# A change to a kernel

A Trainium2 kernel in raw Bass. Each change is traced through the code before it is run; then its result is given, and at the end why.

## The inputs

From the reference program:

~~~python
D_MODEL = 1024
BATCH = 1
SEQ = 128
DEPTH = 2
DEC_BATCH = 1
DEC_SEQ = 128
PAST_LEN = 128
GRID_W = 64
HEAD_DIM = 64
A_HEADS = 6
A_KV_HEADS = 2
A_GROUP = A_HEADS // A_KV_HEADS
WINDOW = 128
B_HEADS = 4
B_DK = 64
B_DV = 64
CHUNK = 64
F_BIAS = 3.0
C_HEADS = 6
C_Q_RANK = 256
C_KV_RANK = 128
C_NOPE = 64
C_ROPE = 32
C_QK = C_NOPE + C_ROPE
C_V = 64
A_Q = A_HEADS * HEAD_DIM
A_KV = A_KV_HEADS * HEAD_DIM
B_QK = B_HEADS * B_DK
B_V = B_HEADS * B_DV
C_OUT = C_HEADS * C_V
D_MIX = A_Q + B_V + C_OUT
IN_SIZES = (A_Q, A_KV, A_KV, B_QK, B_QK, B_V, B_V, 4 * B_HEADS, C_Q_RANK, C_KV_RANK, C_ROPE)
IN_SPLITS = tuple(sum(IN_SIZES[:i + 1]) for i in range(len(IN_SIZES) - 1))
D_IN = sum(IN_SIZES)
D_FF = 2816
N_EXPERTS = 8
TOP_K = 2
D_FF_EXPERT = 3584
N_DENSE = (DEPTH + 1) // 2
N_MOE = DEPTH // 2
Q_BLOCK = 128
ROPE_THETA = 10000.0
EPS = 1e-6
NEG_INF = -1e30
kernel_name = 'hybrid_diffusion_swa_mlstm_mla_step'
~~~

The reference program's inputs, by name, type and shape:

~~~text
x_prompt: float32 [1, 128, 1024]
x_sample: float32 [1, 128, 1024]
c: float32 [1, 1024]
cache_swa_k: float32 [1, 2, 128, 2, 64]
cache_swa_v: float32 [1, 2, 128, 2, 64]
cache_mla_ckv: float32 [1, 2, 128, 128]
cache_mla_krope: float32 [1, 2, 128, 32]
state_mlstm_C: float32 [1, 2, 2, 4, 64, 64]
state_mlstm_n: float32 [1, 2, 2, 4, 64]
state_mlstm_m: float32 [1, 2, 2, 4]
c_ctx: float32 [1024]
ada_w: float32 [2, 1024, 6144]
ada_b: float32 [2, 6144]
norm1_g: float32 [2, 1024]
norm2_g: float32 [2, 1024]
w_in: float32 [2, 1024, 2096]
a_qn_g: float32 [2, 64]
a_kn_g: float32 [2, 64]
a_sink: float32 [2, 6]
b_gate_b: float32 [2, 16]
b_hn_g: float32 [2, 64]
c_qa_g: float32 [2, 256]
c_kva_g: float32 [2, 128]
c_wuq: float32 [2, 256, 576]
c_wukv: float32 [2, 128, 768]
c_qn_g: float32 [2, 96]
c_kn_g: float32 [2, 96]
w_out: float32 [2, 1024, 1024]
ffn_w1: float32 [1, 1024, 2816]
ffn_w3: float32 [1, 1024, 2816]
ffn_w2: float32 [1, 2816, 1024]
moe_router: float32 [1, 1024, 8]
moe_w1: float32 [1, 8, 1024, 3584]
moe_w3: float32 [1, 8, 1024, 3584]
moe_w2: float32 [1, 8, 3584, 1024]
~~~

## The kernel

This version passes the check below. Parts that the changes do not touch are left out, as marked.

~~~python
import concourse.bass as bass
from concourse import mybir
from contextlib import ExitStack
import numpy as np
D = 1024
TOK = 128
DEPTH = 2
KD = D // 128
HD = 64
A_H, A_KV, A_G = 6, 2, 3
B_H = 4
C_H, C_NOPE, C_ROPE, C_V = 6, 64, 32, 64
# ... lines 13 to 19 left out
IN_CUTS = [0, 420, 840, 1260, 1680, D_IN]
FF = 256
# ... lines 22 to 26 left out
SLOT, N_SLOT = 2048, 7
# ... lines 28 to 71 left out
def build_program(nc, I, O):
# ... lines 73 to 75 left out
    with ctx:
        def sb(name, shape, dt=f32):
            return ctx.enter_context(nc.sbuf_tensor(name, shape, dt))
        def sem(name):
            return ctx.enter_context(nc.semaphore(name))
# ... lines 81 to 83 left out
        xnT = sb("xnT", [128, 2, KD, TOK])
# ... lines 85 to 95 left out
        modT = sb("modT", [128, 4, KD, 2])
        modS = sb("modS", [128, 2, KD, 2])
        cT32 = sb("cT32", [128, KD, 32])
        ngT = sb("ngT", [128, 4 * KD])
# ... lines 100 to 107 left out
        bias = sb("bias", [128, 2, 512])
        modrow = sb("modrow", [128, 2, 512])
# ... lines 110 to 115 left out
        PS = ctx.enter_context(nc.psum_tensor("PS", [128, 8, 512], f32))
        def K(name, rows=128):
# ... lines 118 to 124 left out
        def bank(b, n=512, parts=128, a=0):
            return PS[0:parts, b, a:a + n]
# ... lines 127 to 132 left out
        SQ, QK, QKT, VC = 0, 1728, 3456, 5760
# ... lines 134 to 159 left out
        a_hi = parts[:, 0:SLOT].rearrange("p (k t) -> p k t", k=KD)
        a_lo = parts[:, SLOT:2 * SLOT].rearrange("p (k t) -> p k t", k=KD)
# ... lines 162 to 170 left out
        xe_hi = parts[:, 6 * SLOT:6 * SLOT + 1024].rearrange("p (k t) -> p k t", k=KD)
        xe_lo = parts[:, 6 * SLOT + 1024:7 * SLOT].rearrange("p (k t) -> p k t", k=KD)
# ... lines 173 to 188 left out
        def slot(n, words=SLOT):
            return ring[:, n % N_SLOT, 0:words]
        loads = []
        def add(words, src, **dims):
            n = len(loads)
            dst = slot(n, words).rearrange("p (a c) -> p a c", **dims)
            loads.append((dst, [(dst, src)]))
            return n
        def add_up(f, half):
            n = len(loads)
            dst = slot(n).rearrange("p (a c) -> p a c", a=4)
            pair = [(dst[:, :, FF * i:FF * i + FF], rows(I[w][0], 4 * half, 4 * half + 4, FF * f, FF * f + FF))
                    for i, w in enumerate(("ffn_w1", "ffn_w3"))]
            loads.append((dst, pair))
            return n
        def rows(w, k0, k1, c0, c1):
            return w[128 * k0:128 * k1, c0:c1].rearrange("(k p) c -> p k c", p=128)
        EARLY = 1
        N_ADA = 6
        first = {}
        def ada_load(g, k):
            l, c = g // 3, 2048 * (g % 3)
            first["ada", g, k] = add(2048, rows(I["ada_w"][l], k, k + 1, c, c + 2048), a=1)
        def in_load(l, s, n, half):
            c0, c1 = IN_CUTS[n:n + 2]
            first["in", l, s, n, half] = add(4 * (c1 - c0), rows(I["w_in"][l], 4 * half, 4 * half + 4, c0, c1), a=4)
        def out_load(l, s, i):
            n, half = i // 2, i % 2
            first["out", l, s, i] = add(2048, rows(I["w_out"][l], 4 * half, 4 * half + 4, 512 * n, 512 * n + 512), a=4)
        def up_q_load(l, s):
# ... lines 219 to 230 stand in the diff
                i = at_piece[token] = at_piece.get(token, -1) + 1
                if token == "i1":
                    in_load(l, 1, i // 2, i % 2)
                elif token == "a":
                    if i % 9 < KD:
                        ada_load(g_ada, i % 9)
# ... lines 237 to 246 left out
                if token == "A1" and i == 0:
                    g_after_1.append(g_ada)
            early_of.append(g_ada)
            assert at_piece["i1"] == 9 and at_piece["o0"] == 4 and at_piece["a"] % 9 == 8
            assert [at_piece[x] for x in ("A0", "A1", "B0", "B1", "C0", "C1")] == [3, 3, 4, 4, 6, 6]
            assert [at_piece[x] for x in ("t0", "t1", "n1", "g1", "l1", "c1")] == [2, 2, 0, 0, 0, 0] and at_piece["r0"] == 1
            for i in range(4):
                out_load(l, 1, i)
            if l == 0:
                def w2_load(f):
                    first["w2", f] = add(2048, rows(I["ffn_w2"][0], 2 * f, 2 * f + 2, 0, D), a=2)
                for f in range(N_FF):
                    first["up", f, 0] = add_up(f, 0)
                    first["up", f, 1] = add_up(f, 1)
# ... lines 261 to 263 left out
        W0 = len(loads)
        assert g_ada == N_ADA and early_of[0] == 3 + EARLY
        split_loads = list(range(first["up", 0, 0], first["w2", N_FF - 1] + 1))
# ... lines 267 to 270 left out
        for i, n in enumerate(split_loads):
            hi_part[n], lo_part[n] = f_hi(i), f_lo(i)
            hi_after[n] = split_loads[i - N_HI] if i >= N_HI else first["out", 0, 0, 3]
            lo_after[n] = split_loads[i - 2] if i >= 2 else None
        filled, full_at = [0] * N_SLOT, []
# ... lines 276 to 284 stand in the diff
        for f in range(N_FE):
            expert_order += [(kind, f, i) for kind in ("w1", "w3") for i in range(PIECES[f])]
            if f:
                expert_order += [("w2", f - 1, i) for i in range(PIECES[f - 1])]
        expert_order += [("w2", N_FE - 1, i) for i in range(PIECES[N_FE - 1])]
# ... lines 290 to 293 left out
        slot_full = [sem(f"slot_full{i}") for i in range(N_SLOT)]
        slot_used = sem("slot_used")
# ... lines 296 to 299 left out
        adab_in = [sem(f"adab_in{i}") for i in range(2)]
        out_sem = [sem("out_sem0"), sem("out_sem1")]
        state_out = [sem("state_out0"), sem("state_out1")]
        y_out, mod_put, gate_in = sem("y_out"), sem("mod_put"), sem("gate_in")
        zero_put, xe_put, xe_in, y_put = sem("zero_put"), sem("xe_put"), sem("xe_in"), sem("y_put")
# ... lines 305 to 311 stand in the diff
                 "cn_ready", "TC", "TC_ready", "C_mm", "C_heads", "C_headsx", "C_sq", "qkC_ready", "TC1", "TC1_a",
                 "TC1_d", "TC2", "TC2_a", "SC", "nmC", "PC", "PTC", "PTC_a", "PTC_d", "OC", "oC",
                 "absf_ready", "log_ready", "lf_ready", "bc_T", "u_ready", "qkB_T", "uT_S", "run_ready", "M_mm",
                 "Earg_ready", "E_ready", "last_mm", "WT_ready", "ws_arg", "ws_ready", "kw_ready", "num_mm",
                 "state_copied", "num_read", "o_T", "oT_a", "oT_d",
# ... lines 317 to 320 left out
        Q = {n: sem(n) for n in names}
        def summed(eng, n, it=None):
            eng.wait_ge(slot_used, n + 1 if it is None else it * PER_EXPERT + (n + 1))
        block = ctx.enter_context(nc.Block())
        @block.sync
        def _(sp):
            for n, (_, pieces) in enumerate(loads):
# ... lines 328 to 330 left out
                elif m >= 0:
                    sp.wait_ge(slot_used, m + 1)
                for dst, src in pieces:
                    sp.dma_start(dst, src).then_inc(slot_full[n % N_SLOT], 16)
            def expert_loads(e, it):
                for j, (kind, f, i) in enumerate(expert_order):
                    n = W0 + j
                    if kind == "w2":
                        r0 = FE * f + 256 * i
                        src = I["moe_w2"][0][bass.ds(e, 1), r0:r0 + 256, :]
                    else:
                        k = D // PIECES[f]
                        src = I["moe_" + kind][0][bass.ds(e, 1), k * i:k * i + k, FE * f:FE * f + WIDE[f]]
                    src = src.rearrange("e (k p) c -> p (e k) c", p=128)
                    dst = slot(n).rearrange("p (a c) -> p a c", a=src.shape[1])
                    if j < N_SLOT:
                        sp.wait_ge(slot_used, n - N_SLOT + 1)
                    sp.wait_ge(split_done, it * PER_EXPERT + (N_SPLIT + j - N_SLOT + 1))
                    sp.dma_start(dst, src).then_inc(slot_full[n % N_SLOT], 16)
# ... lines 350 to 354 left out
            for j in range(AHEAD):
                n = W0 + j
                sp.wait_ge(split_done, passes * (N_EXP * PER_EXPERT) + (N_SPLIT + j - N_SLOT + 1))
                sp.dma_start(slot(n, 16), I["moe_w1"][0][0, 0:128, 0:16]).then_inc(slot_full[n % N_SLOT], 16)
            sp.wait_ge(y_out, 32)
            for l in range(DEPTH):
                sp.wait_ge(out_sem[l], 16 * 4)
                sp.wait_ge(state_out[l], 16 * 3)
        N_FIRST = 5
        N_SMALL = len(GAIN) + 4 + 2 * 2 * 2 + 1
        @block.gpsimd
        def _(pool):
            pool.wait_ge(slot_full[2], 16)
            for l in range(DEPTH):
                def load(dst, src, **how):
                    pool.dma_start(dst, src, **how).then_inc(small_in[l], 16)
                for name in GAIN:
                    if name == "m0":
                        src = I["state_mlstm_m"][0:1, l, :, :].rearrange("a d h -> a (d h)")
                    else:
                        src = I[name][l:l + 1, :]
                    load(G(l, name), src.broadcast_to([128, src.shape[1]]))
                load(ctx_k[:, l, :], I["cache_swa_k"][0, l].rearrange("t g d -> t (g d)"))
                load(ctx_v[:, l, :], I["cache_swa_v"][0, l].rearrange("t g d -> t (g d)"))
                load(ctx_ckv[:, l, :], I["cache_mla_ckv"][0, l])
                load(ctx_kr[:, l, :], I["cache_mla_krope"][0, l])
                for par in range(2):
                    for d in range(2):
                        dst = C0n0[64 * par:64 * par + 64, l, d, :, :]
                        load(dst[:, :, 0:HD], I["state_mlstm_C"][0, l, d, par:B_H:2].rearrange("h k v -> k h v"))
                        load(dst[:, :, HD:HD + 1],
                             I["state_mlstm_n"][0, l, d, par:B_H:2].rearrange("h (k o) -> k h o", o=1),
                             allow_slow_non_contiguous=True)
                load(m0row[:, 1 + l:2 + l], I["state_mlstm_m"][0, l].rearrange("d (h o) -> (d h) o", o=1))
            load(router[:, :, :], I["moe_router"][0].rearrange("(k p) e -> p k e", p=128))
            for l in range(DEPTH):
                u = 2 * l
                def store(dst, src, s=out_sem[l], **how):
                    pool.dma_start(dst, src, **how).then_inc(s, 16)
                pool.wait_ge(Q["h_ready"], 10 * l + 5)
# ... lines 395 to 408 left out
                for j in range(2):
                    g = 3 * l + 1 + j
                    pool.wait_ge(Q["modrow_ready"], g + 1)
                    for s in range(2):
                        pool.dma_start(MOD[l, j, s, :].rearrange("(j c) -> j c", j=4), modrow[s:128:32, g % 2, :]).then_inc(mod_put, 16)
                    pool.wait_ge(mod_put, 32 * (2 * l + j + 1))
                    for s in range(2):
                        pool.dma_start(gate[:, s, j, :], MOD[l, j, s:s + 1, D * j:D * j + D].broadcast_to([128, D])).then_inc(gate_in, 16)
# ... lines 417 to 440 left out
            for s in range(2):
                for j, dst in enumerate((o, xr)):
                    pool.indirect_dma_start(dst[:, s, :], None, XY.rearrange("b p c -> (b p) c"),
# ... lines 444 to 448 left out
        def _(pe):
            mm, tr = nc.tensor.matmul, nc.tensor.transpose
            def wait(name, v):
                pe.wait_ge(Q[name], v)
            def weights(n):
                pe.wait_ge(slot_full[n % N_SLOT], full_at[n])
                return loads[n][0]
            def split_weights(n):
                pe.wait_ge(split_done, split_at[n] + 1)
                k = loads[n][0].shape[1]
                return [w.rearrange("p (a c) -> p a c", a=k) for w in (hi_part[n], lo_part[n])]
            def mm3(out, s_hi, s_lo, m_hi, m_lo, start, stop):
                mm(out, s_hi, m_hi, start=start, stop=False)
                mm(out, s_hi, m_lo, start=False, stop=False)
                return mm(out, s_lo, m_hi, start=False, stop=stop)
            def T(out, src):
                k = src.shape[0]
                return tr(out, src, ident[0:k, 0:k])
            pe.wait_ge(first_in, 16 * N_FIRST)
            T(bank(0, 2 * KD), crow[:, :])
            T(bank(1, 4 * KD), ngrow[:, :]).then_inc(setup_T, 1)
            pe.wait_ge(c_ready, 1)
            def rows_of(g, k):
                if k == 0 and g:
                    wait("modrow_ready", g)
                w = weights(first["ada", g, k])
                for c in range(4):
                    last = mm(PS[32 * c:32 * c + 32, ada_banks(g)[0], :], cT32[:, k, :], w[:, 0, 512 * c:512 * c + 512],
                              start=(k == 0), stop=(k == KD - 1))
                last.then_inc(slot_used, 1)
            def columns_of(g):
                wait("modrow_ready", g + 1)
                if g:
                    wait("turned_out", g)
                for c in range(4):
                    last = T(bank(ada_banks(g)[1], 128, a=128 * c), modrow[:, g % 2, 128 * c:128 * c + 128])
                last.then_inc(Q["turned"], 1)
            def chunks(g):
                while True:
                    if g == g_after_1[g > early_of[0]]:
                        wait("oC", 2 * (g >= early_of[0]) + 1)
                    for k in range(KD):
                        rows_of(g, k)
                        yield
# ... lines 493 to 505 stand in the diff
                    last = T(bank(4 * s + k // 4, 128, a=128 * (k % 4)), xr[:, s, 128 * k:128 * k + 128])
                last.then_inc(Q["xr_T"], 1)
            def norm_done(l, j, s):
                wait("xnT_a", 4 * l + 2 * j + s + 1)
# ... lines 510 to 516 stand in the diff
                        wait("h_ready", 10 * l + 5 * s + n - 1)
# ... lines 518 to 524 stand in the diff
            def scores_softmax_out(l, s, X, qT, kT, v, n_kt):
                u = 2 * l + s
                b0 = 4 * s
                for hi in range(6):
                    for kt in range(n_kt):
                        a = (hi % 3 * n_kt + kt) * 128
                        last = mm(bank(b0 + hi // 3 * 2 + a // 512, 128, a=a % 512), qT(hi), kT(hi, kt),
# ... lines 532 to 536 left out
                for i in range(6 * n_kt):
                    last = T(bank(b0 + i // 4, 128, a=128 * (i % 4)), p[:, 128 * i:128 * i + 128])
# ... lines 539 to 543 left out
                for hi in range(6):
                    for kt in range(n_kt):
                        i = hi * n_kt + kt
                        last = mm(bank(b0 + 3, HD, a=HD * hi), pT[:, 128 * i:128 * i + 128], v(hi, kt),
# ... lines 548 to 550 left out
            def group_A(l, s):
                u = 2 * l + s
                wait("qkA_ready", u + 1)
                wait("h_ready", 10 * l + 5 * s + 5)
                if s == 1:
                    wait("turned_out", g_after_1[l])
                qk = R(s, QK + 512 * s, 512)
                b0 = 4 * s
                for r in range(3):
                    T(bank(b0, 128, a=128 * r), qk[:, 128 * r:128 * r + 128])
                if s == 0:
                    last = T(bank(b0, 128, a=384), ka_out[:, :])
                else:
                    T(bank(b0, 128, a=384), qk[:, 384:512])
                    last = T(bank(b0 + 1, 128), ctx_k[:, l, :])
# ... lines 566 to 580 left out
            def group_B(l, s):
# ... lines 582 to 585 left out
                mm(bank(b0, 4), K("s_le_t"), lf[:, 0:4], start=True, stop=True)
                mm(bank(b0, 4, a=4), K("s_ge_t"), lf[:, 4:8], start=True, stop=True)
                for i in range(2):
                    T(bank(b0 + 1, 128, a=128 * i), h[:, s, BQ + 128 * i:BQ + 128 * i + 128])
                for i in range(2):
                    last = T(bank(b0 + 1, 128, a=256 + 128 * i), R(s, KS, 256)[:, 128 * i:128 * i + 128])
# ... lines 592 to 595 left out
                T(bank(b0 + 2, 128, parts=8), c_(s, "u"))
# ... lines 597 to 614 left out
                if s == 0:
# ... lines 616 to 619 left out
                    mm(out[:, :, 4:8], to_all(ident[:, 0:1]), m16[:, :, 4:8], start=True, stop=True).then_inc(Q["last_mm"], 1)
# ... lines 621 to 641 left out
            def group_C(l, s):
# ... lines 643 to 665 left out
                last.then_inc(slot_used, 1)
                for n in range(2):
                    last = mm(bank(b0 + 2 + n, 384), t[:, 256:384], ukv[:, 0, 384 * n:384 * n + 384], start=True, stop=True)
                last.then_inc(slot_used if s == 0 else Q["C_mm"], 1)
                yield
                if s == 1:
# ... lines 672 to 675 left out
                    last.then_inc(slot_used, 1)
# ... lines 677 to 699 left out
            def out_proj(l, s):
# ... lines 701 to 707 left out
                if s == 1:
                    wait("turned_out", early_of[l])
                t = oT(s)
                for i in range(4):
# ... lines 712 to 717 left out
                    last.then_inc(slot_used, 1)
# ... lines 719 to 726 left out
            def dense_ffn():
                def up(f, half, s):
# ... lines 729 to 735 left out
                    if s == 1:
                        last.then_inc(slot_used, 1)
# ... lines 738 to 745 left out
                def down(f):
# ... lines 747 to 757 left out
                    last.then_inc(slot_used, 1)
# ... lines 759 to 774 left out
            def routing():
# ... lines 776 to 790 left out
                mm(bank(3, 8, a=16), ones, sel[1], start=False, stop=True).then_inc(Q["pos_mm"], 1)
            def experts():
# ... lines 793 to 800 left out
                def take():
                    for half in range(2):
                        for k in range(4):
                            a = 512 * half + 128 * k
                            last = T(bank(2 + half, 128, a=128 * k), xr[:, 0, a:a + 128])
# ... lines 806 to 812 left out
                with pe.Fori(0, passes) as p:
                    with pe.Fori(0, N_EXP) as e:
# ... lines 815 to 821 left out
                        def up(kind, f):
# ... lines 823 to 825 left out
                            per = KD // PIECES[f]
                            for i in range(PIECES[f]):
# ... lines 828 to 830 left out
                                for k in range(per):
                                    kk = per * i + k
                                    for n in range(WIDE[f] // 512):
                                        cols = slice(512 * n, 512 * n + 512)
                                        last = mm3(bank(b + n), xe_hi[:, kk, :], xe_lo[:, kk, :], hi[:, k, cols], lo[:, k, cols],
                                                   kk == 0, kk == KD - 1)
                                last.then_inc(slot_used, 1)
                        def turn(f):
# ... lines 839 to 841 left out
                            for c in range(WIDE[f] // 128):
                                last = T(bank(6 + c // 4, 128, a=128 * (c % 4)), hid_e[:, 128 * c:128 * c + 128])
                            last.then_inc(Q["e_T"], 1)
                        def down(f, pieces):
# ... lines 846 to 850 left out
                            for i in pieces:
                                hi, lo = expert_weights(("w2", f, i), 2)
                                for n in range(2):
                                    for c in range(2):
                                        a = 128 * (2 * i + c)
                                        cols = slice(512 * n, 512 * n + 512)
# ... lines 857 to 859 left out
                                last.then_inc(slot_used, 1)
# ... lines 861 to 871 left out
                        take()
                        down(N_FE - 1, range(PIECES[N_FE - 1]))
            modulation()
            ada = chunks(EARLY)
            for l in range(DEPTH):
# ... lines 877 to 885 stand in the diff
                next(out1)
                next(out1)
                norm_T(l, 1, 0)
                next(out1)
                next(out1)
                if l == 0:
                    dense_ffn()
                else:
                    norm_T(l, 1, 1)
# ... lines 895 to 899 left out
        def _(act):
            A = nc.scalar.activation
            chain = [0]
            def wait(name, v):
                act.wait_ge(Q[name], v)
# ... lines 905 to 908 left out
            for dst, src, s in ((crow[0:KD, :], I["c_ctx"].rearrange("(k p) -> k p", p=128), first_in),
                                (crow[KD:2 * KD, :], I["c"].rearrange("a (k p) -> (a k) p", p=128), first_in),
                                (cst[:, :], I["consts"], first_in),
                                (ngrow[0:2 * KD, :], I["norm1_g"].rearrange("l (k p) -> (l k) p", p=128), first_in),
                                (ngrow[2 * KD:4 * KD, :], I["norm2_g"].rearrange("l (k p) -> (l k) p", p=128), first_in),
# ... lines 914 to 919 stand in the diff
                for s in range(2):
                    act.dma_start(bias[s:128:32, g % 2, :], I["ada_b"][l, c:c + 2048].rearrange("(j c) -> j c", j=4))\
                        .then_inc(adab_in[g % 2], 16)
            def c_parts():
                act.wait_ge(setup_T, 1)
                act.wait_ge(zeros_ready, 3)
                A(cT32[:, :, 0:2], bank(0, 2 * KD).rearrange("p (s k) -> p k s", s=2), ACT.Silu).then_inc(c_ready, 1)
            def split_hi(n):
                act.wait_ge(slot_full[n % N_SLOT], full_at[n])
                act.wait_ge(slot_used, hi_after[n] + 1)
                A(hi_part[n], slot(n), ACT.Copy).then_inc(hi_ready, 1)
            def chunks(g):
                while True:
                    for _ in range(KD):
                        yield
                    if g + 2 < N_ADA:
                        load_bias(g + 2)
                    g += 1
                    yield
            def modulation():
                c_parts()
                load_bias(0)
# ... lines 942 to 949 stand in the diff
                    wait("x_done", nu - 1)
                elif nu == 0:
                    act.wait_ge(x_in, 32)
                A(xr[:, s, :], x[:, s, :], ACT.Square, accum_out=c_(s, "ssq")).then_inc(Q["ssq_ready"], 1)
# ... lines 954 to 960 stand in the diff
                last.then_inc(Q["xnT_a"], 1)
                if nu in (2, 3):
                    wait("xnT_a", nu + 1)
                    wait("o_T", 2)
                    act.wait_ge(out_sem[0], 16 * 4)
                    act.wait_ge(state_out[0], 16 * 3)
                    A(a_hi[:, 0:4, 128 * s:128 * s + 128], xnT[:, s, 0:4, :], ACT.Copy).then_inc(Q["xs_hi"], 1)
            def in_proj(l, s):
                for n in range(5):
# ... lines 970 to 976 stand in the diff
                wait("nm" + X, u + 1)
                p = R(s, SQ, 6 * n_kt * 128)
                w = 128 * n_kt
                for hi in range(6):
                    last = A(p[:, w * hi:w * hi + w], banks(4 * s + hi // 3 * 2, 3 * w)[:, w * (hi % 3):w * (hi % 3) + w], ACT.Exp,
                             bias=c_(s, "nm")[:, hi:hi + 1], scale=scale, accum_out=c_(s, "ls")[:, hi:hi + 1])
# ... lines 983 to 988 left out
                A(R(s, QK, n), banks(4 * s, n), ACT.Copy).then_inc(Q["PT" + X + "_a"], 1)
                yield
                yield
            def group_A(l, s):
# ... lines 993 to 995 left out
                A(R(s, QKT, n), banks(4 * s, n), ACT.Copy).then_inc(Q["TA_ready"], 1)
                yield
                yield from softmax(l, s, "A", HD ** -0.5, 1 + s)
            def gates_B(l, s):
# ... lines 1000 to 1002 left out
                A(expl, expl, ACT.Ln, bias=1.0).then_inc(Q["log_ready"], 1)
            def group_B(l, s):
                u = 2 * l + s
                wait("bc_T", u + 1)
                A(R(s, QKT, 512), bank(4 * s + 1), ACT.Copy).then_inc(Q["qkB_T"], 1)
# ... lines 1008 to 1020 left out
                if s == 0:
                    wait("num_mm", u + 1)
                    st = R(0, ST, 520, 64)
                    A(st[:, 0:260], bank(3, 260, 64), ACT.Copy)
                    A(st[:, 260:520], bank(0, 260, 64), ACT.Copy).then_inc(Q["state_copied"], 1)
                yield
            def group_C(l, s):
# ... lines 1028 to 1030 left out
                A(R(s, QKT, 384 + 128 * s), bank(b0 + 3, 384 + 128 * s), ACT.Copy).then_inc(Q["TC_ready"], 1)
                yield
                if s == 0:
                    summed(act, first["ukv", l, 0])
# ... lines 1035 to 1037 left out
                def halves(b, n):
                    return PS[:, b:b + 2, 0:n]
                A(R(s, QK, 576).rearrange("p (a n) -> p a n", a=2), halves(b0, 288), ACT.Copy)
                def kv(set_):
                    src = halves(b0 + 2, 384).rearrange("p a (h d) -> p a h d", h=3)
                    dst = heads[:, 6 + 6 * set_:12 + 6 * set_, 0:C_NOPE].rearrange("p (a h) d -> p a h d", a=2)
                    A(dst, src[:, :, :, 0:C_NOPE], ACT.Copy)
                    dst = R(s, VC + 384 * set_, 384).rearrange("p (a h d) -> p a h d", a=2, h=3)
# ... lines 1046 to 1060 left out
                A(R(s, QKT, 1024, 96), banks(b0, 1024, 96), ACT.Copy).then_inc(Q["TC1_a"], 1)
                yield
                if s == 1:
                    wait("TC2", l + 1)
                    A(R(s, QKT + 2048, 256, 96), bank(b0, 256, 96), ACT.Copy).then_inc(Q["TC2_a"], 1)
                yield from softmax(l, s, "C", C_QK ** -0.5, 1 + s)
            def out_proj(l, s):
                wait("o_T", 2 * l + s + 1)
                A(oT(s)[:, 0:512], bank(4 * s), ACT.Copy).then_inc(Q["oT_a"], 1)
# ... lines 1070 to 1084 left out
            def dense_ffn():
                act.wait_ge(zeros_ready, 4)
                for f in range(N_FF):
                    for b in range(3 * f, min(3 * f + 3, 2 * N_EXP + 1)):
                        act.dma_start(XY[b].rearrange("p (a c) -> p a c", a=8),
                                      zeros[:, :].unsqueeze(1).broadcast_to([128, 8, 128])).then_inc(zero_put, 16)
# ... lines 1091 to 1105 left out
                    if f + 2 < N_FF:
                        split_hi(first["up", f + 2, 0])
            def routing():
# ... lines 1109 to 1111 left out
                for s in range(2):
                    wait("xn_T", s + 1)
                    A(xr[:, s, 0:512], bank(4 * s), ACT.Copy).then_inc(Q["xn_a"], 1)
            def expert_hi(it, j, first=False):
                n = W0 + j
                act.wait_ge(slot_full[n % N_SLOT], it * FULL_PER_EXPERT + (filled[n % N_SLOT] + 16 * (j // N_SLOT + 1)))
                if not first:
                    act.wait_ge(slot_used, it * PER_EXPERT + (n - N_HI + 1))
                A(w_hi(j), slot(n), ACT.Copy).then_inc(hi_ready, 1)
            def expert_x(it):
                for half in range(2):
                    act.wait_ge(Q["gather_mm"], it * 2 + (half + 1))
                    A(xe_hi[:, 4 * half:4 * half + 4, :].rearrange("p k t -> p (k t)"), bank(2 + half), ACT.Copy)\
                        .then_inc(Q["xe_hi"], 1)
            def experts():
# ... lines 1127 to 1130 left out
                with act.Fori(0, passes) as p:
                    with act.Fori(0, N_EXP) as e:
# ... lines 1133 to 1135 left out
                        def turned(f):
                            wait_it("e_T", N_FE, f + 1)
                            if f:
                                summed(act, W0 + expert_at["w2", f - 1, min(PIECES[f], PIECES[f - 1]) - 1], it)
                            A(t_hi[:, 0:WIDE[f]], banks(6, WIDE[f]), ACT.Copy).then_inc(Q["e_hT_hi"], 1)
                        def silu(f):
                            summed(act, W0 + expert_at["w1", f, PIECES[f] - 1], it)
# ... lines 1143 to 1145 left out
                        for j, (kind, f, i) in list(enumerate(expert_order))[AHEAD:]:
                            if j == PER_EXPERT - 1:
                                turned(N_FE - 1)
                            expert_hi(it, j)
                            if j == AHEAD + 2:
                                act.wait_ge(slot_used, it * PER_EXPERT + W0)
                                act.wait_ge(y_put, it * 16 + 16)
                                A(y_e[:, 0:512], bank(4), ACT.Copy).then_inc(Q["y_a"], 1)
                            if f < N_FE - 1 and kind == "w3" and i == 2:
                                if f:
                                    turned(f - 1)
                            if f < N_FE - 1 and kind == "w3" and i == 3:
                                silu(f)
                            if f == N_FE - 2 and kind == "w2" and i == 0:
                                turned(f)
# ... lines 1161 to 1165 left out
                act.wait_ge(slot_used, passes * (N_EXP * PER_EXPERT) + W0)
                act.wait_ge(y_put, passes * (16 * N_EXP) + 16)
                A(y_e[:, 0:512], bank(4), ACT.Copy).then_inc(Q["y_a"], 1)
                act.wait_ge(xe_in, passes * (16 * N_EXP))
                act.wait_ge(y_put, passes * (16 * N_EXP) + 32)
                A(n_done, ident[:, 0:1], ACT.Copy).then_inc(Q["y_all"], 1)
            modulation()
            ada = chunks(EARLY)
            for l in range(DEPTH):
                if l == 1:
                    norm(l, 0, 0)
                    norm(l, 0, 1)
# ... lines 1178 to 1183 stand in the diff
                    if l == 1 and i == 3:
                        norm_out(l, 0, 1)
                act.wait_ge(small_in[l], 16 * (N_SMALL + l))
                gates_B(l, 0)
                mixer(l, ada)
                next(out1)
                norm(l, 1, 0)
                if l == 0:
                    split_hi(first["up", 0, 0])
# ... lines 1193 to 1208 left out
        def _(dve):
            v = nc.vector
            TT, TS, STT, RED = v.tensor_tensor, v.tensor_scalar, v.scalar_tensor_tensor, v.tensor_reduce
            chain = [0]
            def wait(name, n):
                dve.wait_ge(Q[name], n)
# ... lines 1215 to 1218 left out
            def rsqrt(s, n):
# ... lines 1220 to 1226 left out
                for _ in range(3):
# ... lines 1228 to 1230 left out
                    else:
                        link(TT(t, y, y, ALU.mult))
                        link(STT(t, t, -0.5, w, ALU.mult, ALU.mult))
                        link(STT(y, t, 1.5, y, ALU.add, ALU.mult))
# ... lines 1235 to 1237 left out
            v.memset(cT32[:, :, :], 0.0).then_inc(zeros_ready, 1)
            v.memset(bias[:, :, :], 0.0).then_inc(zeros_ready, 1)
            v.memset(zeros[:, :], 0.0).then_inc(zeros_ready, 1)
            def gains():
                dve.wait_ge(setup_T, 1)
                v.tensor_copy(ngT[:, :], bank(1, 4 * KD)).then_inc(ng_ready, 1)
                dve.wait_ge(ng_ready, 1)
            def split_lo(n):
                dve.wait_ge(hi_ready, split_at[n] + 1)
                if lo_after[n] is not None:
                    dve.wait_ge(slot_used, lo_after[n] + 1)
# ... lines 1249 to 1260 stand in the diff
                l, i = g // 3, g % 3
                wait("turned", g + 1)
                turned = bank(ada_banks(g)[1]).rearrange("p (c j r) -> p c j r", c=4, j=4)
                for half, col in {0: ((0, 0), (1, 1)), 1: ((1, 2),), 2: ((0, 3),)}[i]:
                    last = v.tensor_copy(modT[:, col, :, :].rearrange("p (j c) s -> p c j s", j=2),
                                         turned[:, :, 2 * half:2 * half + 2, 0:2])
                last.then_inc(Q["turned_out"], 1)
                if i != 1:
                    wait("turned_out", g + 1)
                    j = i // 2
                    gains_l = ngT[:, 2 * KD * j + KD * l:2 * KD * j + KD * l + KD].unsqueeze(2).broadcast_to([128, KD, 2])
                    STT(modS[:, j, :, :], modT[:, 2 * j + 1, :, :], 1.0, gains_l, ALU.add, ALU.mult).then_inc(Q["mod_ready"], 1)
            def chunks(g):
                while True:
                    for _ in range(KD - 1):
                        yield
                    rows_out(g)
                    yield
                    columns_out(g)
                    g += 1
                    yield
            def modulation():
# ... lines 1283 to 1290 stand in the diff
                link(TS(c_(s, "var", 1), c_(s, "ssq"), 1.0 / D, EPS, ALU.mult, ALU.add))
                r = rsqrt(s, 1)
                TS(xr[:, s, :], x[:, s, :], r, None, ALU.mult).then_inc(Q["xr_ready"], 1)
            def norm_out(l, j, s):
                nu = 4 * l + 2 * j + s
                wait("xr_T", nu + 1)
                wait("mod_ready", 2 * l + j + 1)
                for k in range(4, KD):
                    last = TS(xnT[:, s, k, :], bank(4 * s + 1, 128, a=128 * (k - 4)),
                              modS[:, j, k, s:s + 1], modT[:, 2 * j, k, s:s + 1], ALU.mult, ALU.add)
                last.then_inc(Q["xnT_d"], 1)
                if nu in (2, 3):
                    wait("xnT_d", nu + 1)
                    wait("o_T", 2)
                    wait("xs_hi", s + 1)
                    t = slice(128 * s, 128 * s + 128)
                    link(v.tensor_copy(a_hi[:, 4:8, t], xnT[:, s, 4:8, :]))
                    TT(a_lo[:, :, t], xnT[:, s, :, :], a_hi[:, :, t].bitcast(f32), ALU.subtract).then_inc(Q["xs_ready"], 1)
            def rope(x_, out, cos, sin, n, half, tmp):
                x1, x2 = x_[:, :, 0:half], x_[:, :, half:2 * half]
                c = cos.unsqueeze(1).broadcast_to([128, n, half])
                s_ = sin.unsqueeze(1).broadcast_to([128, n, half])
# ... lines 1313 to 1318 left out
            def softmax(l, s, X, scale, n_kt):
# ... lines 1320 to 1325 left out
                if X == "A":
                    sink, mx = G(l, "a_sink"), c_(s, "mx")
                    link(STT(mx, mx, scale, sink, ALU.mult, ALU.max))
# ... lines 1329 to 1343 left out
                TT(o[:, s, a:a + 384].rearrange("p (h d) -> p h d", d=HD), bank(4 * s + 3, 384).rearrange("p (h d) -> p h d", d=HD),
                   c_(s, "rinv").unsqueeze(2).broadcast_to([128, 6, HD]), ALU.mult).then_inc(Q["o" + X], 1)
                yield
            def norms_A(l, s):
                wait("h_ready", 10 * l + 5 * s + 2)
# ... lines 1349 to 1353 left out
                link(TT(R(s, SQ, 512).rearrange("p (h d) -> p h d", h=8), a8.rearrange("p (h d) -> p h d", h=8),
                        r.unsqueeze(2).broadcast_to([128, 8, HD]), ALU.mult))
                qg = G(l, "a_qn_g").unsqueeze(1).broadcast_to([128, 3, HD])
                kg = G(l, "a_kn_g").unsqueeze(1).broadcast_to([128, 2, HD])
# ... lines 1358 to 1378 left out
            def gates_B(l, s):
                wait("h_ready", 10 * l + 5 * s + 4)
                link(TT(c_(s, "g16"), h[:, s, BG:BG + 16], G(l, "b_gate_b"), ALU.add))
                STT(two(s, "absf"), gates_of(s, 1), -1.0, gates_of(s, 1), ALU.mult, ALU.max).then_inc(Q["absf_ready"], 1)
# ... lines 1383 to 1386 left out
            def log_gates_B(l, s):
                wait("log_ready", 2 * l + s + 1)
                STT(two(s, "lf"), gates_of(s, 1), 0.0, two(s, "expl"), ALU.min, ALU.subtract).then_inc(Q["lf_ready"], 1)
# ... lines 1390 to 1480 left out
            def norms_C(l, s):
                u = 2 * l + s
                wait("h_ready", 10 * l + 5 * s + 5)
# ... lines 1484 to 1622 left out
            def expert_lo(it, j, first=False):
                dve.wait_ge(hi_ready, it * PER_EXPERT + (N_SPLIT + j + 1))
                if not first:
                    dve.wait_ge(slot_used, it * PER_EXPERT + (W0 + j - 3 + 1))
                TT(w_lo(j, 3), slot(W0 + j), w_hi(j).bitcast(f32), ALU.subtract).then_inc(split_done, 1)
# ... lines 1628 to 1633 left out
            def experts():
# ... lines 1635 to 1653 left out
                with dve.Fori(0, passes) as p:
                    with dve.Fori(0, N_EXP) as e:
# ... lines 1656 to 1658 left out
                        def turned(f):
# ... lines 1660 to 1666 left out
                        for j, (kind, f, i) in list(enumerate(expert_order))[AHEAD:]:
# ... lines 1668 to 1670 left out
                            if j == AHEAD + 2:
                                dve.wait_ge(slot_used, it * PER_EXPERT + W0)
# ... lines 1673 to 1688 left out
                dve.wait_ge(slot_used, passes * (N_EXP * PER_EXPERT) + W0)
# ... lines 1690 to 1700 left out
            ada = chunks(EARLY)
# ... lines 1702 to 1754 left out
~~~

## The check

Each version is built for the chip and then run in the instruction-level simulator with its race detector on. The run must end, and the outputs must be finite and agree with the reference within bounds. A version can fail by a data race, a semaphore race, a deadlock, NaN or inf, wrong values, a read of memory that it has not written, or a refusal by the build. The simulator fills memory that was never written with NaN and refuses most reads of bytes that still belong to an earlier tile.

## Change 1, to the kernel above

~~~diff
--- before.py
+++ after.py
@@ -219,12 +219,21 @@
             first["uq", l, s] = add(2 * C_H * C_QK, rows(I["c_wuq"][l], 0, 2, 0, C_H * C_QK), a=2)
         def up_kv_load(l, s):
             first["ukv", l, s] = add(C_H * 128, rows(I["c_wukv"][l], 0, 1, 0, C_H * 128), a=1)
-        for g in range(EARLY):
-            for k in range(KD):
-                ada_load(g, k)
+        def first_ada_load(i):
+            n = len(loads)
+            dst = slot(n).rearrange("p (k t c) -> p k t c", k=2, t=2)
+            k, c = 2 * (i % 4), 512 * (i // 4)
+            pair = [(dst[:, :, t, :], rows(I["ada_w"][0], k, k + 2, D * t + c, D * t + c + 512)) for t in range(2)]
+            loads.append((dst, pair))
+            first["ada", 0, i] = n
+        for half in range(2):
+            for i in range(4 * half, 4 * half + 4):
+                first_ada_load(i)
+            for n in range(5):
+                in_load(0, 0, n, half)
         g_ada, early_of, g_after_1 = EARLY, [], []
         for l in range(DEPTH):
-            for i in range(10):
+            for i in range(10 if l else 0):
                 in_load(l, 0, i // 2, i % 2)
             at_piece = {}
             for token in PLAN[l]:
@@ -276,9 +285,11 @@
         for n, (_, pieces) in enumerate(loads):
             filled[n % N_SLOT] += 16 * len(pieces)
             full_at.append(filled[n % N_SLOT])
+        def in_bank(l, s, n):
+            if l == 0 and s == 0:
+                return (2, 3, 0, 4, 7)[n]
+            return 2 + 4 * s + n % 2
         def ada_banks(g):
-            if g < EARLY:
-                return 6, 7
             l = 0 if g < early_of[0] else 1
             return (4, 5) if g < g_after_1[l] else (2, 3)
         expert_order = []
@@ -305,7 +316,7 @@
         y_got = [sem("y_got0"), sem("y_got1")]
         dve_chain, act_chain = sem("dve_chain"), sem("act_chain")
         setup_T, c_ready, ng_ready, zeros_ready = sem("setup_T"), sem("c_ready"), sem("ng_ready"), sem("zeros_ready")
-        names = ["modrow_ready", "turned", "mod_ready", "turned_out",
+        names = ["modrow_ready", "turned", "mod_ready", "turned_out", "rows_h", "turned_h", "out_h", "mod_h",
                  "ssq_ready", "xr_ready", "xr_T", "xnT_a", "xnT_d", "x_done",
                  "h_ready",
                  "qkA_ready", "TA", "TA_ready", "SA", "nmA", "PA", "PTA", "PTA_a", "PTA_d", "OA", "oA",
@@ -493,13 +504,46 @@
                     columns_of(g)
                     g += 1
                     yield
+            def first_rows(half):
+                if half:
+                    wait("out_h", 1)
+                for i in range(4 * half, 4 * half + 4):
+                    w = weights(first["ada", 0, i])
+                    for kk in range(2):
+                        k = 2 * (i % 4) + kk
+                        for c in range(4):
+                            a = 256 * (c % 2)
+                            last = mm(PS[32 * c:32 * c + 32, 6, 0:256], cT32[:, k, :], w[:, kk, c // 2, a:a + 256],
+                                      start=(k == 0), stop=(k == KD - 1))
+                    last.then_inc(slot_used, 1)
+            def first_columns(half):
+                wait("modrow_ready" if half else "rows_h", 1)
+                for i in range(2):
+                    a = 256 * half + 128 * i
+                    last = T(bank(6, 128, a=256 + 128 * i), modrow[:, 0, a:a + 128])
+                last.then_inc(Q["turned" if half else "turned_h"], 1)
             def modulation():
-                for k in range(KD):
-                    if k == KD - 2:
-                        norm_T(0, 0, 0)
-                        norm_T(0, 0, 1)
-                    rows_of(0, k)
-                columns_of(0)
+                first_rows(0)
+                norm_T(0, 0, 0)
+                norm_T(0, 0, 1)
+                first_columns(0)
+            def first_in_proj():
+                def units(half):
+                    for n in range(5):
+                        if half == 0 and n == 3:
+                            wait("xnT_a", 2)
+                        c = IN_CUTS[n + 1] - IN_CUTS[n]
+                        w = weights(first["in", 0, 0, n, half])
+                        for k in range(4):
+                            last = mm(bank(in_bank(0, 0, n), c), xnT[:, 0, 4 * half + k, :], w[:, k, :],
+                                      start=(half == 0 and k == 0), stop=(half == 1 and k == 3))
+                        last.then_inc(slot_used, 1)
+                wait("xnT_a", 1)
+                units(0)
+                first_rows(1)
+                first_columns(1)
+                wait("xnT_d", 1)
+                units(1)
             def norm_T(l, j, s):
                 wait("xr_ready", 4 * l + 2 * j + s + 1)
                 for k in range(KD):
@@ -510,7 +554,6 @@
                 wait("xnT_d", 4 * l + 2 * j + s + 1)
             def in_proj(l, s):
                 norm_done(l, 0, s)
-                b0 = 2 + 4 * s
                 for n in range(5):
                     c = IN_CUTS[n + 1] - IN_CUTS[n]
                     if n >= 2:
@@ -518,7 +561,7 @@
                     for half in range(2):
                         w = weights(first["in", l, s, n, half])
                         for k in range(4):
-                            last = mm(bank(b0 + n % 2, c), xnT[:, s, 4 * half + k, :], w[:, k, :],
+                            last = mm(bank(in_bank(l, s, n), c), xnT[:, s, 4 * half + k, :], w[:, k, :],
                                       start=(half == 0 and k == 0), stop=(half == 1 and k == 3))
                         last.then_inc(slot_used, 1)
                         yield
@@ -877,9 +920,11 @@
                 if l == 1:
                     norm_T(l, 0, 0)
                 in0, out1 = in_proj(l, 0), out_proj(l, 1)
-                for i in range(10):
+                if l == 0:
+                    first_in_proj()
+                for i in range(10 if l else 0):
                     next(in0)
-                    if l == 1 and i == 3:
+                    if i == 3:
                         norm_T(l, 0, 1)
                 mixer(l, ada)
                 next(out1)
@@ -914,6 +959,13 @@
                                 (x[:, 0, :], I["x_prompt"][0], x_in), (x[:, 1, :], I["x_sample"][0], x_in)):
                 act.dma_start(dst, src).then_inc(s, 16)
             def load_bias(g):
+                if g == 0:
+                    for s in range(2):
+                        for t in range(2):
+                            act.dma_start(bias[64 * t + s:64 * t + s + 33:32, 0, :].rearrange("b (h c) -> b h c", h=2),
+                                          I["ada_b"][0, D * t:D * t + D].rearrange("(h b c) -> b h c", h=2, b=2))\
+                                .then_inc(adab_in[0], 16)
+                    return
                 l, c = g // 3, 2048 * (g % 3)
                 if g >= 2:
                     wait("modrow_ready", g - 1)
@@ -942,8 +994,6 @@
                 load_bias(1)
                 norm(0, 0, 0)
                 norm(0, 0, 1)
-                for g in range(EARLY):
-                    load_bias(g + 2)
             def norm(l, j, s):
                 nu = 4 * l + 2 * j + s
                 if nu >= 2:
@@ -954,7 +1004,10 @@
             def norm_out(l, j, s):
                 nu = 4 * l + 2 * j + s
                 wait("xr_T", nu + 1)
-                wait("mod_ready", 2 * l + j + 1)
+                if nu < 2:
+                    wait("mod_h", 1)
+                else:
+                    wait("mod_ready", 2 * l + j + 1)
                 for k in range(4):
                     last = A(xnT[:, s, k, :], bank(4 * s, 128, a=128 * k), ACT.Identity,
                              scale=modS[:, j, k, s:s + 1], bias=modT[:, 2 * j, k, s:s + 1])
@@ -970,7 +1023,7 @@
                     yield
                     summed(act, first["in", l, s, n, 1])
                     c0, c1 = IN_CUTS[n:n + 2]
-                    A(h[:, s, c0:c1], bank(2 + 4 * s + n % 2, c1 - c0), ACT.Copy).then_inc(Q["h_ready"], 1)
+                    A(h[:, s, c0:c1], bank(in_bank(l, s, n), c1 - c0), ACT.Copy).then_inc(Q["h_ready"], 1)
                     yield
             def softmax(l, s, X, scale, n_kt):
                 u = 2 * l + s
@@ -1178,6 +1231,7 @@
                 norm_out(l, 0, 0)
                 if l == 0:
                     norm_out(l, 0, 1)
+                    load_bias(2)
                 in0, out1 = in_proj(l, 0), out_proj(l, 1)
                 for i in range(10):
                     next(in0)
@@ -1249,12 +1303,27 @@
                 TT(lo_part[n], slot(n), hi_part[n].bitcast(f32), ALU.subtract).then_inc(split_done, 1)
             def rows_out(g):
                 summed(dve, first["ada", g, KD - 1])
-                dve.wait_ge(adab_in[g % 2], 32 * (g // 2 + 1))
+                dve.wait_ge(adab_in[g % 2], 32 * (g // 2 + 1) + (32 if g % 2 == 0 else 0))
                 if g >= 2:
                     wait("turned", g - 1)
                     if (g - 2) % 3:
                         dve.wait_ge(gate_in, 32 * gates_by(g - 2))
                 TT(modrow[:, g % 2, :], bank(ada_banks(g)[0]), bias[:, g % 2, :], ALU.add).then_inc(Q["modrow_ready"], 1)
+            def first_out(half):
+                k, r = slice(4 * half, 4 * half + 4), slice(256 * half, 256 * half + 256)
+                summed(dve, first["ada", 0, 4 * half + 3])
+                dve.wait_ge(adab_in[0], 64)
+                TT(modrow[:, 0, r], bank(6, 256), bias[:, 0, r], ALU.add).then_inc(Q["modrow_ready" if half else "rows_h"], 1)
+                wait("turned" if half else "turned_h", 1)
+                turned = bank(6, 256, a=256).rearrange("p (c t b r) -> p c t b r", c=2, t=2, b=2)
+                done = "turned_out" if half else "out_h"
+                for t in range(2):
+                    last = v.tensor_copy(modT[:, t, k, :].rearrange("p (b c) s -> p c b s", b=2), turned[:, :, t, :, 0:2])
+                last.then_inc(Q[done], 1)
+                wait(done, 1)
+                gains_0 = ngT[:, k].unsqueeze(2).broadcast_to([128, 4, 2])
+                STT(modS[:, 0, k, :], modT[:, 1, k, :], 1.0, gains_0, ALU.add, ALU.mult)\
+                    .then_inc(Q["mod_ready" if half else "mod_h"], 1)
             def gates_by(g):
                 return 2 * (g // 3) + g % 3
             def columns_out(g):
@@ -1283,8 +1352,8 @@
                 gains()
                 norm(0, 0, 0)
                 norm(0, 0, 1)
-                rows_out(0)
-                columns_out(0)
+                for half in range(2):
+                    first_out(half)
             def norm(l, j, s):
                 nu = 4 * l + 2 * j + s
                 wait("ssq_ready", nu + 1)
~~~

### Trace

1. The diff, hunk by hunk.
   - Loads: `first_ada_load` gives loads of two pieces each. The order becomes ada 0..3, five `in` half 0, ada 4..7, five `in` half 1.
   - Banks: `in_bank` gives 2, 3, 0, 4, 7 for l=0, s=0. `ada_banks` loses its 6, 7 case.
   - Names: `rows_h`, `turned_h`, `out_h`, `mod_h` are added.
   - PE: `first_rows`, `first_columns` and `first_in_proj` use bank 6 and the five banks. `modulation`, `first_in_proj` and the main loop call them.
   - Scalar: `load_bias(0)` issues four DMAs on `adab_in[0]`. `load_bias(2)` moves after `norm_out`. `norm_out` waits on `mod_h`.
   - Vector: `rows_out` gets a new count. `first_out(half)` replaces `rows_out(0)` and `columns_out(0)`.

2. Load numbers. Ada 0..3 are n=0..3, `in` half 0 is n=4..8, ada 4..7 is n=9..12, and `in` half 1 is n=13..17. PE increments `slot_used` 4, 5, 4, 5 times in that order, reaching 18. `summed(dve, first["ada", 0, 3])` needs 4, the next half needs 13, and `in` n=0 half 1 needs 14. Counts and loads line up. Slots are reused through `slot_used`, and load 7 reuses slot 0 only after ada 0 is consumed.

3. Do both pieces get waited for on PE? `filled[n % N_SLOT] += 16 * len(pieces)` gives `full_at[0]`=32, `full_at[2]`=32, and `full_at[9]`=64 for slot 2. `weights(n)` waits for that full count, so PE is safe.

4. Weight layout. The slot is (k=2, t=2, c=512), 2048 words. For half 1, i=4, `k = 2 * (i % 4)` is 0, so `start` fires at kk=0. At i=7, kk=1, k is 7 and `stop` fires. Quadrant c takes t=c//2 and a=256*(c%2), so d = 1024t + 512half + 256b + column. The chains of the four quadrants are separate zero regions by the Trainium skill's PSUM page.

5. Bias rows. For t=1, s=1, partitions are 65 and 97, with stop 98, inside 128. The source `(h b c)` matches d = 512h + 256b + c. The other rows are zero by memset, and `c_parts` waits for `zeros_ready` 3 before `load_bias(0)`.

6. Turned layout. T number i puts row 64t+32b+r at bank 6 column 256+128i+row. `(c t b r)` reads it with c=i. The destination k is 4half+2b+i, and `(b c)` gives exactly that. Gains use `ngT[:, k]`, the l=0, j=0 part. Values agree.

7. Bank 6 ordering. `first_columns(0)` waits `rows_h` 1, so the vector read of columns 0:256 is over. `first_rows(1)` waits `out_h` 1, so the vector read of 256:512 is over. `first_columns(1)` waits `modrow_ready` 1. No pair is left open here. The transposes clear bits of the bank, but the sums are finished by then.

8. Open chains in banks 2, 3, 0, 4, 7 between `units(0)` and `units(1)`. `first_rows(1)` and `first_columns(1)` touch bank 6 only, so the bits stay. Bank 0 held `norm_T(0,0,0)` data read by scalar, and `xnT_a` 1 closes it. Bank 4 held the s=1 data, and `wait("xnT_a", 2)` at n=3 closes it. `units(1)` waits `xnT_d` 1, so k=4..7 are written.

9. Could the engines wait in a ring? Vector does `first_out(0)` after `slot_used` 4 and `turned_h`. Scalar passes `norm_out` on `mod_h`, and PE then runs `units(0)`. `first_rows(1)` needs `out_h`, already given. `load_bias(2)` waits `modrow_ready` 1, which follows `units(0)` and needs nothing later from scalar. No ring forms.

10. Bias counts. g=0 gives 64 and g=2 gives 96, where `rows_out(2)` wants 32*2+32=96. g=4 gives 128, wanting 32*3+32=128. g=1 wants 32 and g=3 wants 64. `load_bias(2)` starts only after `modrow_ready` 1, so its increments cannot fill the wait for 64.

11. Banks after `first_in_proj`. Scalar copies n=3 from bank 4 (`h_ready` 4) and n=4 from bank 7 (`h_ready` 5). `rows_of(1, 0)` writes bank 4 after `wait("modrow_ready", 1)` only. `in_proj(0, 1)` writes bank 7 at n=1, with an `h_ready` wait only from n=2. Formerly n=3 and n=4 sat in banks 3 and 2. `group_A(0, 0)` waits `h_ready` 5 before its first transpose, so a plan that puts A0 first closes both accesses. `PLAN[0]` is left out. If "a" or the third "i1" comes earlier, this can be a race. It stays possible, not shown.

12. Who else reads the slot semaphores? The Pool block opens with `pool.wait_ge(slot_full[2], 16)`, which the diff leaves alone. Before, load 2 had one piece: one DMA raised `slot_full[2]` from 0 to 16, and load 9 could come only after `slot_used` 3, hence after 16 had been reached. The wait had one meaning.

13. Now load 2 is `first_ada_load(2)` with two pieces. sync issues both `dma_start(dst, src).then_inc(slot_full[n % N_SLOT], 16)` back to back, with no wait between them. The value goes to 32, and Pool waits for 16. Can different increments meet it? The Trainium skill's DMA page says two DMAs in flight sharing a semaphore can fill the count with a mix of engine completions, and that completion is not FIFO per issuing engine. So t=0, t=1, or parts of both can meet the wait, and the other's increment is not ordered with it.

14. Does Pool use the slot's data after that wait? It does not, since it only delays the small loads, so no wrong value follows. The fault would be purely one of the semaphore. Other printed waits on grouped DMAs ask for the whole group: `16 * N_FIRST`, `x_in` 32, `mod_put` 32 per step, 64 for bias. This one asks for half, on every schedule.

15. Weighing. Layout, accumulation, bank 6 and slot counts all close. The forecast is that the race detector objects to Pool's wait for 16 on `slot_full[2]`, met early in the run on any schedule. The bank 4 and bank 7 reuse ranks second, as it depends on unprinted plan lines. If the detector accepts Pool's harmless wait, the riskiest new access is the reuse of bank 7, closed if A0's wait on `h_ready` comes first.

Verdict before the run: it fails with a semaphore race (chance of passing: 30 in 100).

### Result

The version failed with a semaphore race.

~~~text
SemaphoreRace: Pool (I-777) waits for semaphore $102 slot_full2 >= 16, which can be met by SP (I-57) (incremented it to 16) and also by SP (I-58) (incremented it to 32): on hardware the wait may pass after either.
~~~

## Trying a fix

Steps 12 and 13 found this fault. I-57 and I-58 are the two pieces of load 2, which raise `slot_full2` to 16 and 32, while Pool's I-777 still waits for 16. The wait must count both pieces; `full_at[2]` is 32. The other printed `slot_full` waits already use whole-load totals.

~~~diff
--- before.py
+++ after.py
@@ -376,5 +376,5 @@
         @block.gpsimd
         def _(pool):
-            pool.wait_ge(slot_full[2], 16)
+            pool.wait_ge(slot_full[2], full_at[2])
             for l in range(DEPTH):
                 def load(dst, src, **how):
~~~

Pool now waits for 32, which needs both pieces. Load 9 adds to the same semaphore only after `slot_used` 3, and PE gives that only after its own wait for 32, so later increments cannot fill the count. No deadlock follows, since neither piece depends on Pool. The remaining risk is the reuse of banks 4 and 7 from step 11, which rests on the left-out `PLAN[0]`; a likely early A0 closes it. Chance of passing: 72 in 100.

The patched version passed the check.

The run confirms that the whole-load wait clears the message and that no second fault shows in the simulator; the patched version was not run on a chip. The patch cures the fault and keeps the change whole. Pool's small loads may now start only after both pieces of load 2, the order that the wait needs. The forecast's early A0 was a guess at the left-out `PLAN[0]`, and the pass does not show which closure holds there.

## Why change 1 failed

A wait must not be one that different increments can meet. The message gives this rule, and the Trainium skill's DMA page supports it: with two DMAs in flight on one semaphore, an intermediate count does not say which data has landed. Before the change, load 2 was a single DMA, so its one increment alone could meet Pool's wait. After it, the second piece's increment was ordered neither after Pool's wait for 16 nor after the first piece's increment.

A chip would likely not be harmed (not run): Pool reads nothing from slot 2 after the wait, which only holds back its small loads into other buffers.

The trace in hindsight. The forecast of a semaphore race was right, and steps 12 and 13 decided it. Step 14 correctly found that no data hangs on the wait.

Step 11 rested on left-out lines: `PLAN[0]`, and also `g_after_1[0]`, which picks bank 4 or bank 2 for `rows_of(1, 0)`. The patched version leaves the bank choices and their waits as the change made them, and the detector raised nothing there, which settles the doubt in the simulator for this plan. The pass likewise supports the closures of layout, bias counts, bank 6 and the open accumulation chains.

To carry over. When a change splits a load into several DMAs on one semaphore, look for every wait on that semaphore in all engines' programs, including literal counts outside the computed ones. Each must ask for the whole group's total, unless the increments that it leaves out are ordered after the wait or after the increments that it counts.
